# A change to a kernel

A Trainium2 kernel in raw Bass. Each change is traced through the code before it is run; then its result is given, and at the end why.

## The inputs

From the reference program:

~~~python
D_MODEL = 1024
BATCH = 1
SEQ = 256
DEPTH = 1
GRID_W = 64
CTX_LEN = 256
MIX_W = D_MODEL
F_GROUPS = 4
F_DIM = D_MODEL // 8
FOURIER_W = F_GROUPS * F_DIM
GDN_HEADS = 4
GDN_DK = D_MODEL // 8
GDN_DV = D_MODEL // 8
QK_W = GDN_HEADS * GDN_DK
V_W = GDN_HEADS * GDN_DV
IN_W = FOURIER_W + 2 * QK_W + 2 * V_W + 4 * GDN_HEADS
SHORT_CONV = 3
CHUNK = 64
D_FF = ((8 * D_MODEL // 3 + 127) // 128) * 128
EPS = 1e-6
DEPTH_2 = 2
N_MIXERS = 2
N_LAYERS_A = (DEPTH_2 + 1) // 2
N_LAYERS_B = DEPTH_2 // 2
PLE_DIM = 256
CONV_A_WIDTH = 3
D_RNN = D_MODEL
LRU_BLOCK = 256
N_LRU_BLOCKS = D_RNN // LRU_BLOCK
CONV_B_WIDTH = 4
RG_C = 8.0
N_GROUPS = 4
EXPERTS_PER_GROUP = 8
N_EXPERTS = N_GROUPS * EXPERTS_PER_GROUP
TOP_K = 2
D_EXPERT = 512
ROUTE_BLOCK = 128
_drawn_inputs = setup_inputs
def setup_inputs(seed=0):
    out = dict(first_inputs(seed))
    for name, value in second_inputs(seed + 1).items():
        if name != "x":
            out[name + "_2"] = value
    return out
def setup_inputs(seed=0):
    import zlib
    import numpy as np
    out = dict(_drawn_inputs(seed))
    spreads = {}
    factors = {'b_rgate_b_2': 59.177,
     'b_igate_b_2': 31.412,
     'b_router_group_2': 5.198,
     'b_router_expert_2': 4.119,
     'norm_ple_2': 3.757,
     'b_ple_gate_2': 31.043}
    for name, (base, spread) in spreads.items():
        noise = np.random.default_rng([zlib.crc32(name.encode()), seed]).standard_normal(out[name].shape)
        drawn = base * np.exp(spread * noise) if base else spread * noise
        out[name] = __import__('jax').numpy.asarray(drawn.astype(out[name].dtype))
    for name, factor in factors.items():
        out[name] = (out[name] * factor).astype(out[name].dtype)
    return out
~~~

## The kernel

This version passes the check below. Parts that the changes do not touch are left out, as marked.

~~~python
import math
import numpy as np
# ... lines 3 to 8 stand in the diff
ACT = mybir.ActivationFunctionType
AX = mybir.AxisListType.X
P = 128
D = 1024
KT = D // P
SEQ = 256
NH = SEQ // P
HEADS = 4
DFF = 2816
FT = DFF // P
# ... lines 19 to 25 left out
DE = 512
# ... lines 27 to 32 stand in the diff
LN_EXP, SILU, SIGMOID, GELU, EXP, SQRT = (
    f"{n}_and_others" for n in ("natural_log_exp", "silu", "sigmoid", "gelu_apprx_tanh", "exp", "sqrt"))
BANKS = 4
LOG1P = [1.0 / (2 * i + 1) for i in range(8)]
def layout(items):
    at, out = 0, {}
# ... lines 39 to 42 left out
PARAMS, PARAMS_N = layout([
# ... lines 44 to 49 left out
CONSTS, CONSTS_N = layout([
# ... lines 51 to 53 left out
FOURIER, FOURIER_N = layout([("cos_c", P), ("nsin_c", P), ("w_f", 4 * P), ("cos_l", 2 * SEQ), ("sin_l", 2 * SEQ)])
DENSE = [("ada0", 4, CHUNK), ("w_in", 5, CHUNK), ("fourier", 1, FOURIER_N), ("ada1", 4, CHUNK), ("ada2", 4, CHUNK), ("w_out", 2, CHUNK), ("w_up", 11, CHUNK),
# ... lines 56 to 61 stand in the diff
        ("out_b", 4), ("ple1", 8)]
def plan():
    first, n, use, at = {}, 0, {}, 0
    for name, count, _ in DENSE:
        first[name] = n
        n += 6 * PAIRS if name.startswith("moe") else count
    for name, count in USES:
        use[name] = at
        at += count
    free = {}
    for stage in ("ada0", "ada1", "ada2"):
        for c in range(4):
            free[first[stage] + c] = ("dense_full", use[stage] + max(1, 2 * c))
    for c, last in enumerate((4, 8, 10, 12, 14)):
        free[first["w_in"] + c] = ("dense_full", use["kv"] + last)
    free[first["fourier"]] = ("dense_full", use["dft_y"] + 2)
    for stage, users, per, n_chunks in (("w_out", "w_out", 2, 2), ("w_up", "up", 2, 11), ("w_in_a", "in_a", 2, 6),
# ... lines 79 to 86 stand in the diff
        free[first[f"ple{layer}"]] = ("dense_full", use[f"ple{layer}"] + 3)
        free[first[f"ple{layer}"] + 1] = ("dense_full", use[f"ple{layer}"] + 7)
        free[first[f"ple_w{layer}"]] = ("dense_full", use[f"ple{layer}"] + 8)
# ... lines 90 to 97 stand in the diff
])
SEMAPHORES = [
# ... lines 100 to 107 left out
    "tok_mm", "tok_sb", "tok_sb2", "mask_ready", "gates_ready", "lg_mm", "lg_sb", "lg_cols", "route_dve", "route_act", "rank_mm", "route_ready",
# ... lines 109 to 127 stand in the diff
        return params[:, at + a:at + (n if size is None else a + size)]
    def con(name):
        at, n = CONSTS[name]
        return consts[:, at:at + n]
    def wk(name, size=None, off=0):
        at, n = WORK[name]
        return work[:, at + off:at + off + (size or n)]
    def flat(at, n):
        assert at + n <= WORK_N
        return work[:, at:at + n]
# ... lines 138 to 142 left out
    ktok = wk("ktok").rearrange("p (u h d) -> p u h d", u=4, h=HEADS)
    vtok = wk("vtok").rearrange("p (u h d) -> p u h d", u=4, h=HEADS)
    ctxT = wk("ktok").rearrange("p (k t) -> p k t", k=KT)
    zs = wk("zs").rearrange("p (h t) -> p h t", h=HEADS)
    cat = wk("cat").rearrange("p (k t) -> p k t", k=KT)
    uT = wk("oT").rearrange("p (g t) -> p g t", g=4)
    state = wk("S").rearrange("p (d h e) -> p d h e", d=2, h=HEADS)
    oT = wk("oT").rearrange("p (h t) -> p h t", h=HEADS)
    neg = wk("masks", 2 * P).rearrange("p (d t) -> p d t", d=2)
    level = wk("masks", LEVELS * P, 2 * P).rearrange("p (l t) -> p l t", l=LEVELS)
    dtmp = wk("dtmp").rearrange("p (n d h t) -> p n d h t", n=4, d=2, h=HEADS)
# ... lines 154 to 159 left out
    sq2 = wk("dtmp").rearrange("p (k s t) -> p k s t", k=KT, s=2)
# ... lines 161 to 167 stand in the diff
    beta = wk("small", 32, 64).rearrange("p (u c) -> p u c", u=4)
# ... lines 169 to 175 left out
    yT = flat(0, 2048).rearrange("p (k t) -> p k t", k=KT)
    xnT, sq1 = xn[:, :, 0], xn[:, :, 1]
    prod = flat(2048, FT * SEQ).rearrange("p (f t) -> p f t", f=FT)
# ... lines 179 to 201 left out
    yg = flat(0, 2048).rearrange("p (k t) -> p k t", k=KT)
    uu = flat(2048, 2048).rearrange("p (k t) -> p k t", k=KT)
    rr, th, gi = ([flat(4096 + 2048 * (3 * d + i), 2048).rearrange("p (k t) -> p k t", k=KT) for d in range(2)]
                  for i in range(3))
# ... lines 206 to 215 stand in the diff
    block = ctx_block.__enter__()
# ... lines 217 to 226 stand in the diff
        for name, count, size in DENSE:
            base = FIRST[name]
# ... lines 229 to 234 left out
            gate, up = (t[w][layer].rearrange("e (p j) f -> e p (j f)", j=KT) for w in ("w_gate", "w_up"))
            down = t["w_down"][layer].rearrange("e (p j) f -> e p (j f)", j=4)
            chunks = (gate, gate, up, up, down, down)
            for c, w in enumerate(chunks):
# ... lines 239 to 245 stand in the diff
            sp.wait_ge(S["route_ready"], layer + 1)
            over = sp.value_load(flag[0:1, 0:1], min_val=0, max_val=1)
            with sp.If(over > 0):
                gate, up = (t[w][layer].rearrange("e (j p) f -> e p j f", p=P) for w in ("w_gate", "w_up"))
                down = t["w_down"][layer].rearrange("e (j p) f -> e p j f", p=P)
                with sp.Fori(0, E) as e:
                    sp.wait_ge(S[f"ov_down{layer}"], e * 2 + 1)
                    for c, (w, k) in enumerate(((gate, KT), (up, KT), (down, 4))):
                        sp.dma_start(ring[c][:].rearrange("p (j f) -> p j f", j=k), w[e]).then_inc(S[f"ov_full{layer}"], 16)
                sp.wait_ge(S[f"ov_down{layer}"], 2 * E + 1)
                sp.nop()
        sp.wait_ge(S["fin_ready"], 1)
        sp.dma_start(t["out"], yT).then_inc(S["out_store"], 16)
        sp.wait_ge(S["out_store"], 16)
    @block.tensor
    def _(pe):
        mm = nc.tensor.matmul
        count = {}
        def signal(ins, name):
            ins.then_inc(S[name], 1)
            count[name] = count.get(name, 0) + 1
            return count[name]
        def dense(n, tiles, ready=None):
            if n >= BANKS:
                released(pe, n - BANKS)
            for a, b, products in tiles:
                for k, (w, x) in enumerate(products):
                    if ready and a == 0:
# ... lines 274 to 287 stand in the diff
                    pe.wait_ge(S["sq_ready"], 4 * (count.get("norms", 0) + 1) + k // 2 + 1)
# ... lines 289 to 314 left out
        def ada_step(part, m):
            if m < 4:
                ada_rows(part, m)
            if m:
# ... lines 319 to 342 stand in the diff
        w_fourier = arrived(pe, FIRST["fourier"])
        def fo(name, a=0, n=None):
            at, size = FOURIER[name]
# ... lines 346 to 458 left out
                    signal(heads(a3, lambda h: kd[:, d, h], lambda h: vnew[:, d, h]), "ds_mm")
# ... lines 460 to 489 stand in the diff
                released(pe, moe.last_use[layer] - b)
# ... lines 491 to 520 left out
            def scatter(i):
# ... lines 522 to 524 left out
                for q in range(4):
                    if q in (0, 3):
                        pe.wait_ge(S["scat_add"], (i - 1) * 4 + (1 if q == 3 else 0) + layer * (4 * PAIRS + 5) + 1)
# ... lines 528 to 530 left out
                                  start=True, stop=True)
# ... lines 532 to 539 stand in the diff
            with pe.Fori(0, PAIRS) as i:
                pe.wait_ge(S["xg_act"], i + extra + 1)
                pe.wait_ge(S["xg_dve"], i + extra + 1)
                for c, b, sem in ((0, bank[0], "gate_mm"), (2, bank[1], "up_mm")):
# ... lines 544 to 548 left out
                    last.then_inc(S[sem], 1)
                pe.wait_ge(S["scat_add"], i * 4 + layer * (4 * PAIRS + 5) + 1)
# ... lines 551 to 598 left out
        def ple(layer):
# ... lines 600 to 608 stand in the diff
                    (SEQ * i, SEQ * i + SEQ, [(w[:, D * k + P * (2 * b + i):D * k + P * (2 * b + i) + P], pT[:, layer, k])
                                              for k in range(2)]) for i in range(2)])
        moe.last_use = [USE["out_a"] + 3, USE["out_b"] + 3]
# ... lines 612 to 618 stand in the diff
        for d in range(2):
            for j in range(KT):
                at = [((d * 4 + j // 2) * 2 + k) * 256 + P * (j % 2) for k in range(2)]
# ... lines 622 to 628 stand in the diff
    def bc(ap, shape):
        for _ in range(len(shape) - len(ap.shape)):
# ... lines 631 to 633 left out
    def _(act):
        count = {}
        def signal(ins, name):
            ins.then_inc(S[name], 1)
            count[name] = count.get(name, 0) + 1
            return count[name]
        def after(ins):
            act.wait_ge(S["act_step"], signal(ins, "act_step"))
        def free(ins, use):
            ins.then_inc(S[f"dense_free{use % BANKS}"], 1)
        def full(use):
            act.wait_ge(S["dense_full"], use + 1)
        def root(source, out, scale, sem, name):
            act.wait_ge(S[sem], count.get(sem + "s", 0) + 1)
            count[sem + "s"] = count.get(sem + "s", 0) + 1
            after(act.activation(out, source, ACT.Ln, bias=con("eps"), scale=scale))
            signal(act.activation(out, out, ACT.Exp, scale=-0.5), name)
        def squares(src, waits):
            functions(LN_EXP)
            for i, (sem, value) in enumerate(waits):
# ... lines 654 to 659 stand in the diff
        def functions(name):
# ... lines 661 to 663 left out
        act.dma_start(params[:], t["params"]).then_inc(S["param_load"], 16)
        act.dma_start(consts[:], t["consts"]).then_inc(S["const_load"], 16)
        act.wait_ge(S["param_load"], 16)
        act.wait_ge(S["zeroed"], 1)
# ... lines 668 to 673 stand in the diff
        for i in range(4):
            pair = slice(2 * i, 2 * i + 2)
# ... lines 676 to 689 stand in the diff
        functions(SILU)
        for i in range(8):
# ... lines 692 to 700 stand in the diff
        for b in range(2):
# ... lines 702 to 712 left out
        signal(act.activation(gtmp[1], gtmp[1], ACT.Exp, scale=-1.0), "ab_act")
# ... lines 714 to 739 left out
        for u in range(4):
# ... lines 741 to 746 stand in the diff
        for n in range(4):
# ... lines 748 to 758 left out
            for l in range(1, LEVELS):
                for d in range(2):
                    i = 2 * (LEVELS * n + l) + d
                    act.wait_ge(S["lvl_p"], i + 1)
                    signal(act.activation(pmat[:, d], by_head(banks[d][0]), ACT.Copy), "lvl_p_sb")
# ... lines 764 to 790 stand in the diff
            if j >= 2:
# ... lines 792 to 797 stand in the diff
# ... lines 798 to 811 left out
            with act.Fori(0, PAIRS) as i:
# ... lines 813 to 817 left out
                act.activation(hidT, bank[4][:], ACT.Copy).then_inc(S["ht_sb"], 1)
                act.wait_ge(S["down_mm"], i * 2 + 2 * done + 1)
                act.activation(ysb[:, 0:512], bank[6][:], ACT.Copy).then_inc(S["y_act"], 1)
                act.wait_ge(S["pwt_mm"], i + extra + 2)
                act.activation(pwt, bank[4][:, 0:SEQ], ACT.Copy).then_inc(S["pwt_sb"], 1)
            over = act.value_load(flag[0:1, 0:1], min_val=0, max_val=1)
            with act.If(over > 0):
                with act.Fori(0, E) as e:
                    for u in range(NH):
# ... lines 827 to 829 left out
# ... lines 830 to 836 stand in the diff
                full(n)
                for x in range(2):
                    j = 2 * b + x
# ... lines 840 to 855 stand in the diff
# ... lines 856 to 870 left out
# ... lines 871 to 882 stand in the diff
            return m.unsqueeze(1).to_broadcast(shape)
        for n in range(4):
# ... lines 885 to 889 left out
            for l in range(LEVELS):
                for d in range(2):
# ... lines 892 to 900 left out
                    if l == 1:
                        if n < 3:
                            pool.tensor_tensor(kd[:, d], ktok[:, u], bc(decayT[:, d, :, last], shape), ALU.mult)
                        if s:
# ... lines 905 to 910 stand in the diff
                pool.wait_ge(S["onehot"], i + extra + 1)
                pool.wait_ge(S["pwt_mm"], i + extra + 1)
# ... lines 913 to 918 stand in the diff
        count = {}
        def signal(ins, name):
            ins.then_inc(S[name], 1)
            count[name] = count.get(name, 0) + 1
            return count[name]
        def after(ins):
            dve.wait_ge(S["dve_step"], signal(ins, "dve_step"))
        def free(ins, use):
            ins.then_inc(S[f"dense_free{use % BANKS}"], 1)
        def full(use):
# ... lines 929 to 942 stand in the diff
                if k < KT:
                    signal(v.scalar_tensor_tensor(tmp[:, k % 4], yT[:, k], gain(k), rstd, ALU.mult, ALU.mult), "dve_step")
                if k:
                    dve.wait_ge(S["dve_step"], count["dve_step"] - (1 if k < KT else 0))
# ... lines 947 to 979 left out
# ... lines 980 to 986 stand in the diff
            signal(ins, "xn_scaled")
# ... lines 988 to 1035 left out
        shape = [P, HEADS, P]
# ... lines 1037 to 1039 left out
        for n in range(4):
# ... lines 1041 to 1054 left out
                signal(v.tensor_tensor(begc[:, d], beta[:, u, 4 * d:4 * d + 4], egcol[:, d], ALU.mult), "dve_step")
# ... lines 1056 to 1080 left out
            for d in range(2):
# ... lines 1082 to 1091 left out
                if n < 3:
                    dve.wait_ge(S["ds_mm"], e + 1)
                    if n == 0:
                        signal(v.tensor_copy(state[:, d], by_head(a3)), "s_ready")
# ... lines 1096 to 1110 stand in the diff
            free(v.tensor_tensor(prod[:, f], bank[n % BANKS][:, 0:SEQ], sgate[:, f % 2], ALU.mult), n)
        for f in range(FT):
# ... lines 1113 to 1116 left out
            for dy, dx in taps:
# ... lines 1118 to 1123 left out
                else:
# ... lines 1125 to 1132 stand in the diff
            x = full(n)
            dve.wait_ge(S["c_sb"], j + 1)
            ins = v.tensor_tensor(ch[:, j % 2], c_sb[:, j % 2], x[:, SEQ:2 * SEQ], ALU.mult)
# ... lines 1136 to 1138 left out
            if j % 2:
                n = USE["in_a"] + 3 * (j // 2) + 2
                x = full(n)
                for i in range(2):
# ... lines 1143 to 1148 stand in the diff
                x = full(n)
                pair = slice(2 * b, 2 * b + 2)
                free(v.tensor_tensor(hT[:, pair], hT[:, pair], x[:].rearrange("p (k t) -> p k t", k=2), ALU.add), n)
# ... lines 1152 to 1158 stand in the diff
            signal(v.memset(ysb[:, 0:512], 0.0), "y_act")
# ... lines 1160 to 1314 left out
        for d in range(2):
# ... lines 1316 to 1318 left out
            if d == 0:
# ... lines 1320 to 1326 stand in the diff
                       "dve_step")
# ... lines 1328 to 1335 stand in the diff
        roots()
# ... lines 1337 to 1360 left out
        size = 1 << l
# ... lines 1362 to 1376 left out
    w_in, conv = a["w_in"][0], a["w_qkv_conv"][0]
    both = np.stack([a["c"][0], a["c_ctx"]], 1)
# ... lines 1379 to 1393 left out
    params = np.concatenate([parts[n].reshape(P, -1) for n in PARAMS], 1)
    assert params.shape == (P, PARAMS_N) and consts.shape == (P, CONSTS_N) and masks.shape == (P, MASKS_N)
    dft["w_f"] = a["w_fourier"][0].transpose(1, 0, 2).reshape(P, -1)
    def chunks(w, width=512):
# ... lines 1398 to 1404 left out
    dense = ada[:4]
    dense += [c for n in (1024, 1536, 512, 2048, 0) for c in chunks(w_in[:, n:n + 512])]
    dense += [np.concatenate([dft[n] for n in FOURIER], 1)] + ada[4:]
    dense += chunks(a["w_out"][0]) + chunks(tile_order(a["w_up"][0], up_order)) + chunks(a["w_down"][0], P)
# ... lines 1409 to 1428 left out
~~~

## The check

Each version is built for the chip and then run in the instruction-level simulator with its race detector on. The run must end, and the outputs must be finite and agree with the reference within bounds. A version can fail by a data race, a semaphore race, a deadlock, NaN or inf, wrong values, a read of memory that it has not written, or a refusal by the build. The simulator fills memory that was never written with NaN and refuses most reads of bytes that still belong to an earlier tile.

## Change 1, to the kernel above

~~~diff
--- before.py
+++ after.py
@@ -3,6 +3,7 @@
 import concourse.bass as bass
 from concourse import mybir
 F32 = mybir.dt.float32
+F32R = mybir.dt.float32r
 I32 = mybir.dt.int32
 U32 = mybir.dt.uint32
 ALU = mybir.AluOpType
@@ -27,6 +28,7 @@
 SLOTS = 64
 PAIRS = E // 2
 RING = 6
+LOAD_SLOTS = 4
 CHUNK = 4096
 LEVELS = 7
 NEG = -1e30
@@ -56,6 +58,7 @@
          ("w_down", 8, FT * P), ("w_in_a", 6, CHUNK), ("w_out_a", 2, CHUNK), ("moe0", 0, 0), ("ple0", 2, CHUNK),
          ("ple_w0", 1, 2 * D), ("w_in_b", 4, CHUNK), ("gates", 2, CHUNK), ("w_out_b", 2, CHUNK), ("moe1", 0, 0),
          ("ple1", 2, CHUNK), ("ple_w1", 1, 2 * D)]
+SPLIT = ("w_in", "w_out", "w_up", "w_down", "w_in_a", "w_out_a", "ple0", "w_in_b", "w_out_b", "ple1")
 USES = [("ada0", 8), ("kv", 8), ("q", 2), ("z", 2), ("u", 2), ("dft_w", 2), ("vtok", 4), ("dft_b", 4),
         ("ada1", 8), ("dft_y", 2), ("ada2", 8), ("ktok", 4),
         ("w_out", 4), ("up", FT), ("down", 4), ("in_a", 12), ("out_a", 4), ("ple0", 8), ("in_b", 8), ("gates", 16),
@@ -79,8 +82,9 @@
                                         ("w_out_a", "out_a", 2, 2), ("w_in_b", "in_b", 2, 4), ("w_out_b", "out_b", 2, 2)):
         for c in range(n_chunks):
             free[first[stage] + c] = ("dense_full", use[users] + per * (c + 1))
-    for c in range(8):
-        free[first["w_down"] + c] = ("dense_full", use["down"] + c // 2 + 1)
+    for c in range(4):
+        free[first["w_down"] + 2 * c] = ("down_half", c + 1)
+        free[first["w_down"] + 2 * c + 1] = ("dense_full", use["down"] + c + 1)
     for c in range(2):
         free[first["gates"] + c] = ("dense_full", use["gates"] + 16)
     for layer in range(2):
@@ -90,8 +94,28 @@
         for c, (sem, per) in enumerate((("gate_mm", 1), ("gate_mm", 1), ("up_mm", 1), ("up_mm", 1), ("down_mm", 2), ("down_mm", 2))):
             for i in range(PAIRS):
                 free[first[f"moe{layer}"] + 6 * i + c] = (sem, per * (layer * PAIRS + i + 1))
-    return first, use, free
-FIRST, USE, FREE = plan()
+    slot, arrival, load_after, splits, high_slot, high_after = {}, {}, {}, [], {}, {}
+    loads, until, turn = [0] * RING, {}, 0
+    for name, count, _ in DENSE:
+        moe = name.startswith("moe")
+        for c in range(6 if moe else count):
+            n = first[name] + c
+            if moe:
+                r = c
+            elif name == "fourier":
+                r = RING - 1
+            else:
+                r, turn = turn % LOAD_SLOTS, turn + 1
+            slot[n], arrival[n], load_after[n] = r, 16 * (loads[r] + 1), until.get(r)
+            loads[r] += PAIRS if moe else 1
+            until[r] = free[n + 6 * (PAIRS - 1)] if moe else free[n]
+            if name in SPLIT:
+                r = LOAD_SLOTS + len(splits) % 2
+                high_slot[n], high_after[n] = r, until.get(r)
+                until[r] = free[n]
+                splits.append(n)
+    return first, use, free, slot, arrival, load_after, splits, high_slot, high_after
+FIRST, USE, FREE, SLOT, ARRIVAL, LOAD_AFTER, SPLITS, HIGH_SLOT, HIGH_AFTER = plan()
 WORK, WORK_N = layout([
     ("kc", 2048), ("vc", 2048), ("qc", 1024), ("ktok", 2048), ("vtok", 2048), ("zs", 1024), ("cat", 2048),
     ("S", 1024), ("oT", 1024), ("masks", MASKS_N), ("dtmp", 4096), ("small", 328),
@@ -109,19 +133,29 @@
     "onehot", "onehot_w", "gather_mm", "xg_act", "xg_dve", "gate_mm", "up_mm", "sg_sb", "hh_sb", "t_mm", "ht_sb",
     "down_mm", "y_act", "y_dve", "pwt_mm", "pwt_sb", "scat_mm", "scat_add", "moe_done",
     "lru_log", "lru_exp", "lru_var", "lru_sqrt", "lru_h", "fin_ready",
+    "down_half", "w_high", "w_low", "x_high", "prod_ready", "y_ready", "cat_gated", "lru_mul",
 ] + [f"slot_full{r}" for r in range(RING)] + [f"dense_free{b}" for b in range(BANKS)] \
   + [f"ov_{what}{layer}" for layer in range(2) for what in ("full", "gu", "sg", "hh", "t", "ht", "down", "add")]
 def build(nc, t):
     S = {name: nc.alloc_semaphore(name) for name in SEMAPHORES}
-    ring = [nc.alloc_sbuf_tensor(f"ring{r}", [P, CHUNK], F32) for r in range(RING)]
+    rounded = {}
+    def both_ways(name, shape):
+        tensor = nc.alloc_sbuf_tensor(name, shape, F32)
+        at = nc.sbuf_base - 4 * int(np.prod(shape[1:]))
+        rounded[tensor.name] = nc.alloc_sbuf_tensor_at(f"{name}_rounded", shape, F32R, offset=at)
+        return tensor
+    def rv(ap):
+        return bass.AP(rounded[ap.tensor.name], ap.offset, ap.ap)
+    ring = [both_ways(f"ring{r}", [P, CHUNK]) for r in range(RING)]
     bank = [nc.alloc_psum_tensor(f"bank{b}", [P, 512], F32) for b in range(8)]
     hT = nc.alloc_sbuf_tensor("hT", [P, KT, SEQ], F32)
-    xn = nc.alloc_sbuf_tensor("xn", [P, KT, 2, SEQ], F32)
-    params = nc.alloc_sbuf_tensor("params", [P, PARAMS_N], F32)
+    xn = both_ways("xn", [P, KT, 2, SEQ])
+    params = both_ways("params", [P, PARAMS_N])
     consts = nc.alloc_sbuf_tensor("consts", [P, CONSTS_N], F32)
-    work = nc.alloc_sbuf_tensor("work", [P, WORK_N], F32)
+    work = both_ways("work", [P, WORK_N])
     mod = nc.alloc_sbuf_tensor("mod", [P, 48, 2], F32)
     gains = nc.alloc_sbuf_tensor("gains", [P, 5, KT], F32)
+    w_abh = both_ways("w_abh", [P, KT * 16])
     flag = nc.alloc_sbuf_tensor("flag", [P, 1], I32)
     def par(name, a=0, size=None):
         at, n = PARAMS[name]
@@ -161,7 +195,7 @@
     sqk = wk("dtmp", 1024, 3072).rearrange("p (n t) -> p n t", n=2)
     ada_row = wk("cat", 1024, 1024).rearrange("p (m n) -> p m n", m=2)
     c_cols = wk("S", KT * 32).rearrange("p (k m) -> p k m", k=KT)
-    ab_rows = wk("dtmp", 512)
+    ab_rows = wk("S", 512, 512)
     fo_w = wk("dtmp", 1024).rearrange("p (x n) -> p x n", x=2)
     fo_b = wk("dtmp", 2048, 1024).rearrange("p (x u g e) -> p x u g e", x=2, u=2, g=4)
     ab = wk("small", 64, 0).rearrange("p (u c) -> p u c", u=4)
@@ -206,10 +240,18 @@
     a_sq = [xn[:, :, d] for d in range(2)]
     nls = flat(17408, 16)
     nlt = [flat(17424 + 16 * i, 16) for i in range(5)]
+    xh2 = wk("dtmp").rearrange("p (k s t) -> p k s t", k=KT, s=2)
+    cath = wk("ktok").rearrange("p (k t) -> p k t", k=KT)
+    prodh = flat(10240, FT * SEQ).rearrange("p (f t) -> p f t", f=FT)
+    yh = flat(4096, 2048).rearrange("p (k t) -> p k t", k=KT)
+    xh = sq1
     pT = flat(16384, 1024).rearrange("p (l k t) -> p l k t", l=2, k=2)
     def arrived(eng, n):
-        eng.wait_ge(S[f"slot_full{n % RING}"], 16 * (n // RING + 1))
-        return ring[n % RING]
+        eng.wait_ge(S[f"slot_full{SLOT[n]}"], ARRIVAL[n])
+        return ring[SLOT[n]]
+    def parts_of(n):
+        size = FT * P if FIRST["w_down"] <= n < FIRST["w_down"] + 8 else CHUNK
+        return (0, size // 2), (size // 2, size)
     def released(eng, n):
         eng.wait_ge(S[f"dense_free{n % BANKS}"], n // BANKS + 1)
     ctx_block = nc.Block()
@@ -217,10 +259,10 @@
     @block.sync
     def _(sp):
         def load(n, src, size):
-            if n >= RING:
-                sem, value = FREE[n - RING]
+            if LOAD_AFTER[n]:
+                sem, value = LOAD_AFTER[n]
                 sp.wait_ge(S[sem], value)
-            sp.dma_start(ring[n % RING][:, 0:size], src).then_inc(S[f"slot_full{n % RING}"], 16)
+            sp.dma_start(ring[SLOT[n]][:, 0:size], src).then_inc(S[f"slot_full{SLOT[n]}"], 16)
         sp.dma_start(ctxT, t["ctx"]).then_inc(S["ctx_load"], 16)
         sp.dma_start(hT[:], t["x"]).then_inc(S["x_load"], 16)
         seen = 0
@@ -239,7 +281,7 @@
                 load(base + c, w[c % 2], CHUNK)
             with sp.Fori(1, PAIRS) as i:
                 for c, w in enumerate(chunks):
-                    r = (base + c) % RING
+                    r = SLOT[base + c]
                     sem, value = FREE[base + c]
                     sp.wait_ge(S[sem], value + (i - 1) * (2 if c >= 4 else 1))
                     sp.dma_start(ring[r][:], w[i * 2 + c % 2]).then_inc(S[f"slot_full{r}"], 16)
@@ -274,14 +316,32 @@
                         pe.wait_ge(S[ready[0]], ready[1] + k)
                     last = mm(bank[n % BANKS][:, a:b], w, x, start=k == 0, stop=k == len(products) - 1)
             assert signal(last, "dense_full") == n + 1
+        def dense_split(use, tiles, x, ready, n_k=KT, width=512):
+            if use >= BANKS:
+                released(pe, use - BANKS)
+            n = x[0][0].shape[-1]
+            for i, (chunk, tile) in enumerate(tiles):
+                out = bank[use % BANKS][:, n * i:n * i + n]
+                high, low = ring[HIGH_SLOT[chunk]], ring[SLOT[chunk]]
+                for k in range(n_k):
+                    if k in (0, n_k // 2):
+                        pe.wait_ge(S["w_low"], 2 * SPLITS.index(chunk) + (1 if k == 0 else 2))
+                    if ready and i == 0:
+                        pe.wait_ge(S[ready[0]], ready[1] + k)
+                    at = k * width + tile * P
+                    for j, (w, part) in enumerate(((high, 0), (high, 1), (low, 0))):
+                        last = mm(out, rv(w[:, at:at + P]), rv(x[part][k]), start=k == 0 and j == 0,
+                                  stop=k == n_k - 1 and j == 2)
+                if n_k == FT and i == 0:
+                    signal(last, "down_half")
+            assert signal(last, "dense_full") == use + 1
         def weights(n, tile, n_k=KT, width=512):
             w = arrived(pe, n)
             return [w[:, k * width + tile * P:k * width + tile * P + P] for k in range(n_k)]
-        def projection(stage, chunk, uses, x, ready=None):
+        def projection(stage, chunk, uses, x, ready):
             for b in range(uses):
-                tiles = [weights(FIRST[chunk] + b // 2, (2 * b + i) % 4) for i in range(2)]
-                dense(USE[stage] + b, [(SEQ * i, SEQ * i + SEQ, list(zip(tiles[i], x))) for i in range(2)],
-                      ready if b == 0 else None)
+                dense_split(USE[stage] + b, [(FIRST[chunk] + b // 2, (2 * b + i) % 4) for i in range(2)], x,
+                            None if b else ready)
         def sum_squares():
             for k in range(KT):
                 if k % 2 == 0:
@@ -319,24 +379,24 @@
                 ada_columns(part, m - 1)
         for m in range(5):
             ada_step(0, m)
-        both = [xn[:, k].rearrange("p s t -> p (s t)") for k in range(KT)]
-        w_ab = par("w_ab").rearrange("p (k c) -> p k c", k=KT)
+        both = [[x[:, k].rearrange("p s t -> p (s t)") for k in range(KT)] for x in (xh2, xn)]
+        w_ab = [w.rearrange("p (k c) -> p k c", k=KT) for w in (w_abh[:], par("w_ab"))]
         for k in range(KT):
             pe.wait_ge(S["xn_ready"], k + 1)
-            last = mm(bank[7][0:16, :], w_ab[:, k], both[k], start=k == 0, stop=k == KT - 1)
+            for j, (w, x) in enumerate(((0, 0), (0, 1), (1, 0))):
+                last = mm(bank[7][0:16, :], rv(w_ab[w][:, k]), rv(both[x][k]), start=k == 0 and j == 0,
+                          stop=k == KT - 1 and j == 2)
         signal(last, "ab_mm")
         for i in range(8):
-            w = weights(FIRST["w_in"] + i // 4, i % 4)
-            dense(USE["kv"] + i, [(0, 512, list(zip(w, both)))])
+            dense_split(USE["kv"] + i, [(FIRST["w_in"] + i // 4, i % 4)], both, None)
         pe.wait_ge(S["ab_sb"], 1)
         for u in range(4):
             last = nc.tensor.transpose(bank[6][:, 16 * u:16 * u + 16], ab_rows[0:16, P * u:P * u + P], ident[0:16, 0:16])
         signal(last, "ab_cols")
-        x_lat = [xn[:, k, 1] for k in range(KT)]
+        x_lat = [[x[:, k, 1] for k in range(KT)] for x in (xh2, xn)]
         def four(stage, c):
             for b in range(2):
-                tiles = [weights(FIRST["w_in"] + c, 2 * b + i) for i in range(2)]
-                dense(USE[stage] + b, [(SEQ * i, SEQ * i + SEQ, list(zip(tiles[i], x_lat))) for i in range(2)])
+                dense_split(USE[stage] + b, [(FIRST["w_in"] + c, 2 * b + i) for i in range(2)], x_lat, None)
         four("q", 2)
         four("z", 3)
         four("u", 4)
@@ -460,30 +520,23 @@
         for b in range(2):
             pe.wait_ge(S["o_sq"], b + 1)
             signal(mm(bank[4 + b][:], ones, sqk[:, b], start=True, stop=True), "o_ss")
-        pe.wait_ge(S["cat_ready"], 4)
-        projection("w_out", "w_out", 4, [cat[:, k] for k in range(KT)])
+        projection("w_out", "w_out", 4, [[x[:, k] for k in range(KT)] for x in (cath, cat)], ("cat_ready", 1))
         xs = [xnT[:, k] for k in range(KT)]
+        xparts = [[x[:, k] for k in range(KT)] for x in (xh, xnT)]
         def norm_input():
             sum_squares()
             n_normed[0] += 1
             return "xn_ready", KT * (n_normed[0] - 1) + 1
         sum_squares()
         ready = norm_input()
-        projection("up", "w_up", FT, xs, ready)
-        for b in range(BANKS):
-            released(pe, USE["up"] + FT - 1 - b)
+        projection("up", "w_up", FT, xparts, ready)
         for b in range(4):
-            tiles = []
-            for i in range(2):
-                w = arrived(pe, FIRST["w_down"] + 2 * b + i)
-                tiles.append((SEQ * i, SEQ * i + SEQ, [(w[:, P * k:P * k + P], prod[:, k]) for k in range(FT)]))
-            dense(USE["down"] + b, tiles)
+            dense_split(USE["down"] + b, [(FIRST["w_down"] + 2 * b + i, 0) for i in range(2)],
+                        [[x[:, k] for k in range(FT)] for x in (prodh, prod)], None if b else ("prod_ready", 1), FT, P)
         sum_squares()
         ready = norm_input()
-        projection("in_a", "w_in_a", 12, xs, ready)
-        for b in range(2):
-            released(pe, USE["in_a"] + 11 - b)
-        projection("out_a", "w_out_a", 4, [yT[:, k] for k in range(KT)])
+        projection("in_a", "w_in_a", 12, xparts, ready)
+        projection("out_a", "w_out_a", 4, [[x[:, k] for k in range(KT)] for x in (yh, yT)], ("y_ready", 1))
         def moe(layer):
             pe.wait_ge(S["xn_ready"], norm_input()[1] + KT - 1)
             for b in range(BANKS):
@@ -532,8 +585,8 @@
                     last.then_inc(S["scat_mm"], 1)
             def arrived_pair(i, c):
                 n = FIRST[f"moe{layer}"] + c
-                pe.wait_ge(S[f"slot_full{n % RING}"], i * 16 + 16 * (n // RING + 1))
-                return ring[n % RING]
+                pe.wait_ge(S[f"slot_full{SLOT[n]}"], i * 16 + ARRIVAL[n])
+                return ring[SLOT[n]]
             pe.wait_ge(S["tok_sb"], 2 * (layer + 1))
             pe.wait_ge(S["tok_sb2"], 2 * (layer + 1))
             gather(0)
@@ -600,9 +653,8 @@
             ready = norm_input()
             for b in range(4):
                 chunk = FIRST[f"ple{layer}"] + b // 2
-                tiles = [weights(chunk, (2 * b + i) % 4) for i in range(2)]
-                dense(USE[f"ple{layer}"] + 2 * b, [(SEQ * i, SEQ * i + SEQ, list(zip(tiles[i], xs))) for i in range(2)],
-                      None if b else ready)
+                dense_split(USE[f"ple{layer}"] + 2 * b, [(chunk, (2 * b + i) % 4) for i in range(2)], xparts,
+                            None if b else ready)
                 w = arrived(pe, FIRST[f"ple_w{layer}"])
                 pe.wait_ge(S["p_load"], 16)
                 dense(USE[f"ple{layer}"] + 2 * b + 1, [
@@ -612,7 +664,7 @@
         moe(0)
         ple(0)
         ready = norm_input()
-        projection("in_b", "w_in_b", 8, xs, ready)
+        projection("in_b", "w_in_b", 8, xparts, ready)
         for b in range(4):
             released(pe, USE["in_b"] + b)
         wr, wi = (arrived(pe, FIRST["gates"] + x) for x in range(2))
@@ -622,7 +674,7 @@
                 dense(USE["gates"] + KT * d + j, [
                     (SEQ * x, SEQ * x + SEQ, [(w[:, at[k]:at[k] + P], uu[:, 2 * (j // 2) + k]) for k in range(2)])
                     for x, w in enumerate((wr, wi))])
-        projection("out_b", "w_out_b", 4, [rr[0][:, k] for k in range(KT)], ("lru_h", 1))
+        projection("out_b", "w_out_b", 4, [[rr[d][:, k] for k in range(KT)] for d in (1, 0)], ("lru_h", 1))
         moe(1)
         ple(1)
         sum_squares()
@@ -654,6 +706,30 @@
                 act.wait_ge(S[sem], value)
                 signal(act.activation(sq1[:, 2 * i:2 * i + 2], src[:, 2 * i:2 * i + 2], ACT.Square), "sq_ready")
             root(bank[4][:, 0:SEQ], bank[5][:, 0:SEQ], 1.0 / D, "ss_ready", "rstd_ready")
+        def split_next():
+            n = SPLITS[count.get("splits", 0)]
+            count["splits"] = count.get("splits", 0) + 1
+            w = arrived(act, n)
+            if HIGH_AFTER[n]:
+                sem, value = HIGH_AFTER[n]
+                act.wait_ge(S[sem], value)
+            for a, b in parts_of(n):
+                signal(act.activation(rv(ring[HIGH_SLOT[n]][:, a:b]), w[:, a:b], ACT.Copy), "w_high")
+        def high(out, x):
+            signal(act.activation(rv(out), x, ACT.Copy), "x_high")
+        def scaled_input(at=None):
+            first = count.get("scaled", KT)
+            count["scaled"] = first + KT
+            for k in range(KT + 1):
+                if k < KT:
+                    act.wait_ge(S["xn_scaled"], first + k + 1)
+                    if at is None:
+                        high(xh[:, k], xnT[:, k])
+                        continue
+                    signal(act.activation(xnT[:, k], xnT[:, k], ACT.Identity, bias=mod[:, at + k, 0:1]), "act_step")
+                if k and at is not None:
+                    act.wait_ge(S["act_step"], count["act_step"] - (1 if k < KT else 0))
+                    high(xh[:, k - 1], xnT[:, k - 1])
         def uses_free(first):
             return [(f"dense_free{n % BANKS}", n // BANKS + 1) for n in range(first, first + 4)]
         held = {}
@@ -668,6 +744,7 @@
         signal(act.activation(c_cols[:, :, 0:2], par("c").rearrange("p (k m) -> p k m", k=KT), ACT.Silu), "c_cols")
         functions(LN_EXP)
         signal(act.activation(alog_e, par("a_log"), ACT.Exp), "ab_act")
+        high(w_abh[:], par("w_ab"))
         act.wait_ge(S["const_load"], 16)
         act.wait_ge(S["ctx_load"], 16)
         act.wait_ge(S["x_load"], 16)
@@ -676,14 +753,17 @@
             act.activation(sq2[:, pair, 0], ctxT[:, pair], ACT.Square)
             signal(act.activation(sq2[:, pair, 1], hT[:, pair], ACT.Square), "sq_ready")
         root(bank[4][:], bank[5][:], 1.0 / D, "ss_ready", "rstd_ready")
-        def shifts(at, count_before, sequences):
-            for k in range(KT):
-                act.wait_ge(S["xn_scaled"], count_before + k + 1)
-                for s in sequences:
-                    column = mod[:, at + k, (1 - s if len(sequences) == 2 else 0):][:, 0:1]
-                    last = act.activation(xn[:, k, s], xn[:, k, s], ACT.Identity, bias=column)
-                signal(last, "xn_ready")
-        shifts(0, 0, (0, 1))
+        split_next()
+        for k in range(KT + 1):
+            if k < KT:
+                act.wait_ge(S["xn_scaled"], k + 1)
+                for s in range(2):
+                    last = act.activation(xn[:, k, s], xn[:, k, s], ACT.Identity, bias=mod[:, k, 1 - s:2 - s])
+                signal(last, "act_step")
+            if k:
+                act.wait_ge(S["act_step"], count["act_step"] - (1 if k < KT else 0))
+                high(xh2[:, k - 1], xn[:, k - 1])
+        split_next()
         act.dma_start(wk("masks"), t["masks"]).then_inc(S["mask_load"], 16)
         act.wait_ge(S["ab_mm"], 1)
         signal(act.activation(ab_rows[0:16, :], bank[7][0:16, :], ACT.Copy), "ab_sb")
@@ -692,9 +772,12 @@
             released(act, USE["kv"] + i)
             x = (kc if i < 4 else vc)[:, i % 4]
             signal(act.activation(x, x, ACT.Silu), "silu_ready")
+            if i in (3, 7):
+                split_next()
         for b in range(2):
             released(act, USE["q"] + b)
             signal(act.activation(qc[:, 2 * b:2 * b + 2], qc[:, 2 * b:2 * b + 2], ACT.Silu), "silu_ready")
+        split_next()
         for b in range(2):
             full(USE["z"] + b)
             free(act.activation(wk("zs", 512, 512 * b), bank[(USE["z"] + b) % BANKS][:], ACT.Silu), USE["z"] + b)
@@ -741,6 +824,8 @@
             n = USE["ktok"] + u
             full(n)
             free(act.activation(wk("ktok", 512, 512 * u), bank[n % BANKS][:], ACT.Copy), n)
+        split_next()
+        split_next()
         banks = [[bank[0], bank[1], bank[4], bank[5]], [bank[2], bank[3], bank[6], bank[7]]]
         def by_head(b):
             return b[:].rearrange("p (h t) -> p h t", h=HEADS)
@@ -764,27 +849,45 @@
             for d in range(2):
                 act.wait_ge(S["vn_mm"], 2 * n + d + 1)
                 signal(act.activation(vnew[:, d], by_head(banks[d][1]), ACT.Copy), "vn_sb")
+        for k in range(4):
+            high(cath[:, k], cat[:, k])
         act.wait_ge(S["o_ready"], 4)
         for b in range(2):
             signal(act.activation(sqk[:, b], wk("oT", 512, 512 * b), ACT.Square), "o_sq")
         for b in range(2):
             root(bank[4 + b][:], bank[6 + b][:], 1.0 / P, "o_ss", "o_rstd")
+        for h in range(HEADS):
+            act.wait_ge(S["cat_gated"], h + 1)
+            high(cath[:, 4 + h], cat[:, 4 + h])
         act.dma_start(pT, t["p"]).then_inc(S["p_load"], 16)
         def rows(stage):
             for b in range(4):
                 n = USE[stage] + b
+                if stage == "down":
+                    split_next()
                 full(n)
                 free(act.activation(yT[:, 2 * b:2 * b + 2], bank[n % BANKS][:], ACT.Copy), n)
+                if stage == "down" or b % 2:
+                    split_next()
             squares(yT, uses_free(USE[stage]))
         rows("w_out")
         squares(hT, [("h_ready", 2 * i + 2) for i in range(4)])
-        shifts(24, KT, (0,))
+        scaled_input(24)
         functions(SILU)
         for f in range(FT):
+            if f % 2:
+                full(USE["up"] + f)
+                split_next()
             act.wait_ge(S["ffn_conv"], f + 1)
             signal(act.activation(sgate[:, f % 2], acc[:, f % 4], ACT.Silu), "ffn_silu")
+            if f:
+                released(act, USE["up"] + f - 1)
+                high(prodh[:, f - 1], prod[:, f - 1])
+        released(act, USE["up"] + FT - 1)
+        high(prodh[:, FT - 1], prod[:, FT - 1])
         rows("down")
         squares(hT, [("h_ready", 8 + 2 * i + 2) for i in range(4)])
+        scaled_input()
         for j in range(KT):
             n = USE["in_a"] + 3 * (j // 2) + j % 2
             full(n)
@@ -792,6 +895,13 @@
                 m = USE["in_a"] + 3 * ((j - 2) // 2) + j % 2
                 released(act, m)
             signal(act.activation(c_sb[:, j % 2], bank[n % BANKS][:, 0:SEQ], ACT.Copy), "c_sb")
+            if j in (1, 2, 3, 5, 6, 7):
+                split_next()
+            if j in (3, 5, 7):
+                released(act, USE["in_a"] + 3 * (j // 2) - 1)
+                high(yh[:, j - 3:j - 1], yT[:, j - 3:j - 1])
+        released(act, USE["in_a"] + 11)
+        high(yh[:, 6:8], yT[:, 6:8])
         def moe(layer):
             squares(hT, uses_free(USE[("out_a", "out_b")[layer]]))
             for m in (0, 2):
@@ -830,7 +940,10 @@
                         act.activation(hidT, bank[4][:], ACT.Copy).then_inc(S[f"ov_ht{layer}"], 1)
         def ple(layer):
             held.clear()
+            split_next()
+            split_next()
             squares(hT, [("moe_done", layer + 1)] * 4)
+            scaled_input()
             functions(SIGMOID)
             for b in range(4):
                 n = USE[f"ple{layer}"] + 2 * b
@@ -840,16 +953,23 @@
                     last = act.activation(gsb[:, j], bank[n % BANKS][:, SEQ * x:SEQ * x + SEQ], ACT.Sigmoid,
                                           bias=par("b_ple", 8 * layer + j, 1))
                 free(last, n)
+                if layer == 0 and b % 2:
+                    split_next()
         moe(0)
         ple(0)
         squares(hT, [("h_ready", 16 + i + 1) for i in range(4)])
+        scaled_input()
         act.wait_ge(S["lru_log"], 1)
         signal(act.activation(nlt[1], nlt[1], ACT.Exp, scale=-1.0), "lru_exp")
         functions(GELU)
+        split_next()
+        split_next()
         for b in range(4):
             n = USE["in_b"] + 4 + b
             full(n)
             free(act.activation(yg[:, 2 * b:2 * b + 2], bank[n % BANKS][:], ACT.Gelu_apprx_tanh), n)
+            if b == 1:
+                split_next()
         functions(SIGMOID)
         for i in range(2 * KT + 1):
             if i < 2 * KT:
@@ -871,12 +991,26 @@
         for d in range(2):
             act.wait_ge(S["lru_var"], d + 1)
             signal(act.activation(th[d], th[d], ACT.Sqrt, scale=-1.0), "lru_sqrt")
+        split_next()
+        for k in range(KT):
+            act.wait_ge(S["lru_mul"], k + 1)
+            high(rr[1][:, k], rr[0][:, k])
         moe(1)
         ple(1)
         squares(hT, [("h_ready", 20 + i + 1) for i in range(4)])
     @block.gpsimd
     def _(pool):
         pool.memset(wk("S", KT * 32), 0.0).then_inc(S["zeroed"], 1)
+        n_split = [0]
+        def split_low(chunks):
+            for _ in range(chunks):
+                n = SPLITS[n_split[0]]
+                for i, (a, b) in enumerate(parts_of(n)):
+                    pool.wait_ge(S["w_high"], 2 * n_split[0] + i + 1)
+                    w = ring[SLOT[n]][:, a:b]
+                    pool.tensor_tensor(rv(w), w, ring[HIGH_SLOT[n]][:, a:b], ALU.subtract).then_inc(S["w_low"], 1)
+                n_split[0] += 1
+        split_low(5)
         pool.wait_ge(S["mask_load"], 16)
         shape = [P, HEADS, P]
         def heads(m):
@@ -905,6 +1039,7 @@
                             pool.tensor_tensor(qd[:, d], qd[:, d], qc[:, :, P * half:P * half + P], ALU.mult)
                         pool.tensor_tensor(xmat[:, d], vtok[:, u], bc(beta[:, u, 4 * d:4 * d + 4], shape), ALU.mult)\
                             .then_inc(S["g_pool"], 1)
+        split_low(2 + 11 + 8 + 6 + 2)
         for layer in range(2):
             done, extra = layer * PAIRS, layer * (PAIRS + 1)
             with pool.Fori(0, PAIRS) as i:
@@ -913,6 +1048,7 @@
                 for u in range(NH):
                     last = pool.tensor_tensor(onehw[:, u], oneh[:, u], bc(wgt[:, u, bass.ds(i * 2, 2)], [P, 2, SLOTS]), ALU.mult)
                 last.then_inc(S["onehot_w"], 1)
+            split_low((2 + 4 + 2, 2)[layer])
     @block.vector
     def _(dve):
         v = nc.vector
@@ -929,14 +1065,21 @@
             dve.wait_ge(S["dense_full"], use + 1)
             return bank[use % BANKS]
         rstd = bank[5][:, 0:SEQ]
+        def low(x, high, name):
+            count["highs"] = count.get("highs", 0) + 1
+            dve.wait_ge(S["x_high"], count["highs"])
+            signal(v.tensor_tensor(rv(x), x, high, ALU.subtract), name)
         def roots():
             count["roots"] = count.get("roots", 0) + 1
             dve.wait_ge(S["rstd_ready"], count["roots"])
-        def scaled(src, gain, ready="xn_ready"):
+        def scaled(src, gain, split=True):
             roots()
-            for k in range(KT):
-                ins = v.scalar_tensor_tensor(xnT[:, k], src[:, k], gain(k), rstd, ALU.mult, ALU.mult)
-                signal(ins, ready)
+            for k in range(KT + 2):
+                if k < KT:
+                    signal(v.scalar_tensor_tensor(xnT[:, k], src[:, k], gain(k), rstd, ALU.mult, ALU.mult),
+                           "xn_scaled" if split else "xn_ready")
+                if k >= 2 and split:
+                    low(xnT[:, k - 2], xh[:, k - 2], "xn_ready")
         def residual(gain):
             roots()
             for k in range(KT + 1):
@@ -980,7 +1123,12 @@
         roots()
         dve.wait_ge(S["ctx_load"], 16)
         dve.wait_ge(S["x_load"], 16)
-        for k in range(KT):
+        low(par("w_ab"), w_abh[:], "dve_step")
+        for k in range(KT + 2):
+            if k >= 2:
+                low(xn[:, k - 2], xh2[:, k - 2], "xn_ready")
+            if k >= KT:
+                continue
             for s, src in enumerate((ctxT, hT)):
                 ins = v.scalar_tensor_tensor(xn[:, k, s], src[:, k], gains[:, s, k:k + 1], bank[5][:, SEQ * s:SEQ * s + SEQ],
                                              ALU.mult, ALU.mult)
@@ -1096,15 +1244,19 @@
                     else:
                         after(v.tensor_tensor(pmat[:, d], state[:, d], bc(egl[:, d], shape), ALU.mult))
                         signal(v.tensor_tensor(state[:, d], pmat[:, d], by_head(a3), ALU.add), "s_ready")
+        for k in range(4):
+            low(cat[:, k], cath[:, k], "cat_ready")
         for b in range(2):
             dve.wait_ge(S["o_rstd"], b + 1)
             o = wk("oT", 512, 512 * b)
             after(v.scalar_tensor_tensor(o, o, par("g_gdn"), bank[6 + b][:], ALU.mult, ALU.mult))
             for i in range(2):
                 h = 2 * b + i
-                signal(v.tensor_tensor(cat[:, 4 + h], oT[:, h], zs[:, h], ALU.mult), "cat_ready")
+                signal(v.tensor_tensor(cat[:, 4 + h], oT[:, h], zs[:, h], ALU.mult), "cat_gated")
+        for h in range(HEADS):
+            low(cat[:, 4 + h], cath[:, 4 + h], "cat_ready")
         residual(lambda k: gains[:, 3, k:k + 1])
-        scaled(hT, lambda k: gains[:, 2, k:k + 1], "xn_scaled")
+        scaled(hT, lambda k: gains[:, 2, k:k + 1])
         def gated(f):
             n = USE["up"] + f
             dve.wait_ge(S["ffn_silu"], f + 1)
@@ -1125,8 +1277,17 @@
                     after(ins)
             if f:
                 gated(f - 1)
+            if f >= 2:
+                low(prod[:, f - 2], prodh[:, f - 2], "prod_ready")
         gated(FT - 1)
+        for f in (FT - 2, FT - 1):
+            low(prod[:, f], prodh[:, f], "prod_ready")
         residual(lambda k: gains[:, 4, k:k + 1])
+        def low_pair(k):
+            count["highs"] += 1
+            dve.wait_ge(S["x_high"], count["highs"])
+            for i in (k, k + 1):
+                signal(v.tensor_tensor(rv(yT[:, i]), yT[:, i], yh[:, i], ALU.subtract), "y_ready")
         scaled(hT, lambda k: par("norm_mix", k, 1))
         for j in range(KT):
             n = USE["in_a"] + 3 * (j // 2) + j % 2
@@ -1143,6 +1304,9 @@
                     m = j - 1 + i
                     ins = v.tensor_tensor(yT[:, m], x[:, SEQ * i:SEQ * i + SEQ], cu[:, m % 4], ALU.mult)
                 free(ins, n)
+                if j > 1:
+                    low_pair(j - 3)
+        low_pair(6)
         def add_output(stage):
             for b in range(4):
                 n = USE[stage] + b
@@ -1152,7 +1316,7 @@
         add_output("out_a")
         def moe(layer):
             done, extra = layer * PAIRS, layer * (PAIRS + 1)
-            scaled(hT, lambda k: par("norm_ffn", 8 * layer + k, 1))
+            scaled(hT, lambda k: par("norm_ffn", 8 * layer + k, 1), False)
             for m in (1, 3):
                 dve.wait_ge(S["tok_mm"], 4 * layer + m + 1)
                 signal(v.tensor_copy(xtok[:, m // 2, 512:1024], bank[m][:]), "tok_sb2")
@@ -1320,7 +1484,7 @@
                 for j in range(KT):
                     last = v.tensor_tensor_scan(gi[0][:, j], rr[0][:, j], th[0][:, j], 0.0, ALU.mult, ALU.add)
         back = slice(None, None, -1)
-        for i in range(KT + 2):
+        for i in range(KT + 4):
             before = count["dve_step"]
             if i < KT:
                 signal(v.tensor_tensor_scan(gi[1][:, i, back], rr[1][:, i, back], th[1][:, i, back], 0.0, ALU.mult, ALU.add),
@@ -1328,8 +1492,10 @@
             dve.wait_ge(S["dve_step"], before)
             if 1 <= i <= KT:
                 signal(v.tensor_tensor(rr[0][:, i - 1], gi[0][:, i - 1], gi[1][:, i - 1], ALU.add), "dve_step")
-            if i >= 2:
-                signal(v.tensor_tensor(rr[0][:, i - 2], rr[0][:, i - 2], yg[:, i - 2], ALU.mult), "lru_h")
+            if 2 <= i < KT + 2:
+                signal(v.tensor_tensor(rr[0][:, i - 2], rr[0][:, i - 2], yg[:, i - 2], ALU.mult), "lru_mul")
+            if i >= 4:
+                low(rr[0][:, i - 4], rr[1][:, i - 4], "lru_h")
         add_output("out_b")
         moe(1)
         ple(1)
~~~

### Trace

1. Hunks in order.
- `F32R`, `LOAD_SLOTS = 4` and `SPLIT` are added.
- `plan`: even `w_down` chunks free on `down_half`. Loads rotate over slots 0-3, `fourier` takes slot 5, MoE takes 0-5, and high parts alternate between slots 4 and 5.
- Eight new semaphores. `both_ways` gives F32R aliases of `ring`, `xn`, `params`, `work` and the new `w_abh`.
- `ab_rows` moves from `dtmp` to `S[512:1024]`. New views: `xh2` (dtmp), `cath` (ktok), `prodh` (10240..15872), `yh` (4096..6144), `xh` = `sq1`.
- SP `load` uses `LOAD_AFTER`.
- PE: `dense_split` does three F32R products per k. Several `released` blocks and `cat_ready 4` go.
- ACT: `split_next`, `high`, `scaled_input`.
- Pool: `split_low`.
- DVE: `low`, `low_pair`, the new `scaled`, `cat_gated`, `lru_mul`.

2. Slots. ada0 takes turns 0-3 (slots 0-3), `w_in` chunks 0-4 take slots 0,1,2,3,0, `fourier` takes 5, ada1 takes 1,2,3,0. The high slots of `w_in` are 4,5,4,5,4. `fourier` is planned after `w_in`, so `LOAD_AFTER` for it is the free of chunk 3, `use["kv"]+12`. `w_out` has split indices 5 and 6. The high part of chunk 0 goes to slot 5 after the `fourier` free (`dft_y`+2); chunk 1 goes to slot 4 after `kv`+14. No load goes to slot 4 outside MoE.

3. Split counts. `SPLITS` holds 5+2+11+8+6+2 = 34, then 2+4+2+2 = 10, total 44. Pool runs 5, 29, 8, 2 = 44. ACT runs 2+2+1 = 5, then 2 (`w_out`), `rows("w_out")` 2, odd f 11, `rows("down")` 8, `in_a` 6: 34 before `moe(0)`. After it come 2+2+3+1 = 8, and `ple(1)` adds 2. The totals agree.

4. Can `split_next` block ACT on work that needs ACT? Chunk 2 splits at i=3 and needs `dense_full` ≥ `kv`+4. Those uses need chunk 0 and `xn_ready`, both issued earlier. Chunk 4 loads to slot 0 after `kv`+4 and takes high slot 4 after `kv`+10 (q done); it is split after the q silus. In `up`, f=1 splits chunk 2, whose high slot waits for `up`+2, which `full(USE["up"]+1)` already covers. f=17 splits chunk 10, and f=19 and f=21 split `w_down` 0 and 1. In `rows("down")`, b=0 splits chunk 2 after `down_half` 1 and chunk 3 after `down`+1. b=3 splits `w_in_a` 0 after `down_half` 4, which needs chunk 6, split at b=2. None of these closes a cycle.

5. `x_high` pairing. Up to `moe(0)`, ACT issues highs in this order: `w_abh` 1, `xh2` 8, `cath` 4+4, `xh` 8, `prodh` 22, `xh` 8, `yh` 4. DVE waits in the same order, with `low_pair` counting one per pair. At j=3 ACT writes `yh[0:2]` after `released(in_a+2)`, the use whose `free` sits on the last `yT` write of the pair. DVE runs `low_pair(0)` at j=3, and j=5 and j=7 give pairs 2 and 4. `y_ready` reaches 8. In `scaled`, ACT waits `xn_scaled` from first = 8, which follows the 8 increments of the first norm. `moe` passes `split=False` and adds none, and ACT calls no `scaled_input` there. The counts match.

6. `ab_rows` in `S[512:1024]`. The pool memset and `c_cols` cover `S[0:256]`. ACT writes rows 0:16 after `ab_mm` and PE reads them after `ab_sb`. `state` is written only in the scan, after `ds_mm`, which PE signals later. The move keeps it clear of `xh2`.

7. `xh2` against `dtmp` users. It overwrites `sq2` after `xn_scaled`, which follows `rstd_ready` and so the PE sum of squares. PE reads `xh2` through `four("u", 4)`. `sqk` = `dtmp[1024... ]` is in fact `wk("dtmp", 1024, 3072)`, floats 3072..4096, which is `xh2[:, 6:8]`. In the old code `xn` alone fed q, z and u, so `sqk` was free early. Is `sqk` written for q/k norms before u finishes? The writers between the z silus and the ktok copies (lines 702-739, 988-1035) are left out. The printed write (`o_sq`) comes after the scan. `fo_w` and `fo_b` come from dft uses, after u in `USES`. The printed lines show no conflict here.

8. `cath` overwrites `ktok`. ACT writes `cath[:, 0:4]` = `ktok[0:1024]` (u = 0, 1) right after its last `vn_mm` wait, value 8. Pool reads `ktok[:, u]` into `kd` only for n < 3, and PE's later `ds_mm` products consume `kd`, so those reads precede `vn_mm` 8 if the Pool signal covers them. DVE lines at n=3 that might read `ktok` are left out.

9. The read of `cat[:, 0:4]` by `high(cath[:, k], cat[:, k])` carries no wait of its own. The old PE wait was `cat_ready 4`, counting only the four gated heads, so the Fourier half was ordered through the earlier chain. ACT has since waited on `vn_mm` from the same PE chain. The writer is left out. DVE's in-place `low(cat[:, k])` waits on `x_high`.

10. Removed waits. `released(up+21-b)` is replaced by `prod_ready` per k. `low(prod[f-2])` follows `x_high`, which follows `released(up+f-2)`. `released(in_a+11-b)` is replaced by `y_ready`. `prodh` at 10240.. sits above `prod` (2048..7680); `acc` and `sgate` offsets are left out. `yh` at 4096..6144 against `c_sb`, `ch` and `cu` is likewise unseen.

11. `xh` = `sq1`. ACT writes it after `xn_scaled`, behind the sum of squares. The next `squares` rewrites `sq1` after waits on later uses, which follow the projection's reads. In `ple`, PE reads `xnT` and `xh` only in split uses. `rr[1][:, k]` is overwritten after `lru_mul` k+1, issued two trips after scan k with `dve_step` waits between; `low` at i ≥ 4 lags by two more.

12. MoE handover. The first loads of `moe0` into slots 4 and 5 wait on the `w_out_a` frees. `ple0`'s high parts wait on `down_mm` 32, and its loads wait on `gate_mm`/`up_mm` 16 or `down_mm`. The overflow branch DMAs into `ring[0..2]`; SP runs it before later loads if line order holds (lines 229-234 are left out). `split_next` waits for those loads.

13. Operands. ACT, Pool and DVE write F32R outputs in SBUF; Pool touches no PSUM. In-place subtracts read and write identical addresses. The Trainium skill, page "PSUM — Partial Sum Buffer", notes that float32r matmuls force the full column group but clear only the written quadrants; the M=16 group in `bank[7]` starts with `start=True`. Split groups in one bank run one after the other, so the second `start` finds the first finished. SBUF grows by 512 bytes for `w_abh`. Numerically, hi·hi + hi·lo + lo·hi drops only lo·lo.

14. Weighing. No printed line gives a certain fault: counts, slots and waits close. Possible faults rest on unseen lines: an early `sqk` write over `xh2[:, 6:8]`, late `ktok` readers, or overlap with `yh`/`prodh`; any could show as a data race. The riskiest new access is ACT's overwrite of a high slot, closed by `act.wait_ge(S[sem], value)` on `HIGH_AFTER[n]`. The forecast is a pass, with a race as the main risk.

Verdict before the run: it passes the check (chance of passing: 50 in 100).

### Result

The version read memory that it had not written, or went out of bounds.

~~~text
RuntimeError: Attempt to read data for sbuf tensor w_abh (id: 28) accessed memory that's potentially conflicting with
  - w_abh_rounded_58 (line 145, 
~~~

## Trying a fix

The message, cut after "line 145,", says that a read through the name `w_abh` meets bytes tied to the overlapping allocation `w_abh_rounded`. The change makes both names in `both_ways`. ACT writes only the second, by `high(w_abh[:], par("w_ab"))`, whose output is `rv(out)`. DVE waits for `x_high` 1, then `low(par("w_ab"), w_abh[:], "dve_step")` reads the first name, which nothing has written. The order is right; the name is wrong. The repair must read each rounded high part through the name that wrote it. The same slip stands in `split_low`, reading `ring[HIGH_SLOT[n]]`, and in `low_pair`, reading `yh`. Mending `low` itself also covers `xh2`, `cath`, `xh`, `prodh` and `rr[1]`. The `x` operands were written through the plain name and stay.

~~~diff
--- before.py
+++ after.py
@@ -1009,5 +1009,5 @@
                     pool.wait_ge(S["w_high"], 2 * n_split[0] + i + 1)
                     w = ring[SLOT[n]][:, a:b]
-                    pool.tensor_tensor(rv(w), w, ring[HIGH_SLOT[n]][:, a:b], ALU.subtract).then_inc(S["w_low"], 1)
+                    pool.tensor_tensor(rv(w), w, rv(ring[HIGH_SLOT[n]][:, a:b]), ALU.subtract).then_inc(S["w_low"], 1)
                 n_split[0] += 1
         split_low(5)
@@ -1069,5 +1069,5 @@
             count["highs"] = count.get("highs", 0) + 1
             dve.wait_ge(S["x_high"], count["highs"])
-            signal(v.tensor_tensor(rv(x), x, high, ALU.subtract), name)
+            signal(v.tensor_tensor(rv(x), x, rv(high), ALU.subtract), name)
         def roots():
             count["roots"] = count.get("roots", 0) + 1
@@ -1288,5 +1288,5 @@
             dve.wait_ge(S["x_high"], count["highs"])
             for i in (k, k + 1):
-                signal(v.tensor_tensor(rv(yT[:, i]), yT[:, i], yh[:, i], ALU.subtract), "y_ready")
+                signal(v.tensor_tensor(rv(yT[:, i]), yT[:, i], rv(yh[:, i]), ALU.subtract), "y_ready")
         scaled(hT, lambda k: par("norm_mix", k, 1))
         for j in range(KT):
~~~

Every high part is now written and read through its F32R name, while each `x` is still written and read plainly before its in-place rounding. No count, wait or address changes. The new risk is a subtract with one F32 and one F32R input, which the build could refuse. The run stopped early, so a race over `dtmp`, `ktok` or the `yh` and `prodh` ranges may still be hidden. That keeps the chance moderate. Chance of passing: 60 in 100.

The patched version passed the check.

The run confirms that reading the high parts through `rv` passes the whole check, with the mixed F32 and F32R inputs accepted; it was not run on a chip. The patch only quiets the check: addresses, waits and counts stay as before. It gives up no overlap and no part of the change. The hunks for `split_low` and `low_pair` were not tested alone, so the need for each is not proven.

## Why change 1 failed

The rule comes from the check and its message: bytes that two tensor names share are, in the reads that the simulator checks, to be read through the name that last wrote them. Before the change each buffer had one name, so no read could differ from its write. Both names address the same bytes (`offset=at`) and `x_high` orders the read, so the code points to the checker alone objecting; neither version was run on a chip.

The trace in hindsight. Step 5 paired the `x_high` counts and ended "The counts match" without asking under which name each high part is written and read. Step 13 looked at `w_abh` only for size: "SBUF grows by 512 bytes for `w_abh`". Step 1 had listed the F32R aliases, yet no step looked for a writer of the plain `w_abh`, a new tensor with no DMA or memset under its own name. Step 14 examined the high slot only for overwrite order. Its sentence "No printed line gives a certain fault" was therefore false, and the risk it named, a data race, was not the one that stopped the run. Step 12 slips, without bearing on the failure, in adding "or `down_mm`" for the loads of `ple0`: its two chunks take slots 2 and 3, which MoE frees on `up_mm` only. The races feared in step 14 rest on lines that the patched version keeps unchanged, and that version passed.

To carry over. When a change aliases an SBUF range under a second tensor name, check for each read that the last write of those bytes used the same name; a new buffer written only through its alias must be read through the alias wherever the simulator checks the read, as it does most reads.
